# A change to a kernel

A Trainium2 kernel in raw Bass. Each change is traced through the code before it is run; then its result is given, and at the end why.

## The inputs

From the reference program:

~~~python
D_MODEL = 1024
BATCH = 1
SEQ = 512
DEPTH = 1
GRID_W = 64
CTX_LEN = 256
DN_HEADS = 4
DN_DK = 128
DN_DV = 128
DN_QK = DN_HEADS * DN_DK
DN_WIDTH = DN_HEADS * DN_DV
DN_CONV_DIM = 2 * DN_QK + DN_WIDTH
SHORT_CONV = 7
CHUNK = 64
CF_CH = 512
CF_K = 31
D_MIX = DN_WIDTH + CF_CH
OFF_Z = DN_CONV_DIM
OFF_BA = OFF_Z + DN_WIDTH
OFF_CF = OFF_BA + 4 * DN_HEADS
D_IN = OFF_CF + 2 * CF_CH
N_EXPERTS = 64
TOP_K = 6
N_GROUPS = 8
TOPK_GROUPS = 4
D_EXPERT = 256
D_SHARED = 256
ROUTED_SCALE = 2.5
MOE_BLOCK = 128
EPS = 1e-6
DEPTH_2 = 2
HEAD_DIM = 64
D_MIX_2 = D_MODEL
N_GH = 4
GROUP_W = N_GH * HEAD_DIM
IDX_HEADS = 8
IDX_DIM = 64
TOPK_MAX = 256
RET_THETA = 10000.0
GLA_DK = HEAD_DIM // 2
GLA_RANK = 16
GLA_TAU = 16.0
DIFF_DK = HEAD_DIM // 2
ROPE_THETA = 500000.0
ROPE_FRAC = 4
D_FF = 4 * D_MODEL
Q_BLOCK = 128
NEG_INF = -1e30
IN_COLS = sum(IN_SPLITS)
_drawn_inputs = setup_inputs
def setup_inputs(seed=0):
    out = dict(first_inputs(seed))
    for name, value in second_inputs(seed + 1).items():
        if name != "x":
            out[name + "_2"] = value
    return out
def setup_inputs(seed=0):
    import zlib
    import numpy as np
    out = dict(_drawn_inputs(seed))
    spreads = {}
    factors = {'c_ctx': 3.892,
     'dn_norm_g': 2.672,
     'cf_ln_g': 2.974,
     'cf_ln_b': 3.465,
     'attn_pre_g_2': 2.794,
     'attn_post_g_2': 5.723,
     'mlp_pre_g_2': 5.631,
     'mlp_post_g_2': 5.83,
     'gla_ba_2': 5.307,
     'lam_q1_2': 5.341,
     'lam_k1_2': 4.022,
     'lam_q2_2': 8.0,
     'lam_k2_2': 6.051,
     'head_norm_g_2': 5.362}
    for name, (base, spread) in spreads.items():
        noise = np.random.default_rng([zlib.crc32(name.encode()), seed]).standard_normal(out[name].shape)
        drawn = base * np.exp(spread * noise) if base else spread * noise
        out[name] = jnp.asarray(drawn.astype(out[name].dtype))
    for name, factor in factors.items():
        out[name] = (out[name] * factor).astype(out[name].dtype)
    return out
~~~

## The kernel

This version passes the check below. Parts that the changes do not touch are left out, as marked.

~~~python
from contextlib import ExitStack
import math
import numpy as np
import concourse.bass as bass
from concourse import mybir
F32 = mybir.dt.float32
I32 = mybir.dt.int32
U32 = mybir.dt.uint32
ACT = mybir.ActivationFunctionType
ALU = mybir.AluOpType
AX = mybir.AxisListType
P = 128
T = 512
NT = T // P
# ... lines 15 to 30 left out
        self.sem = nc.alloc_semaphore(name)
        ctx.sems.append(self.sem)
        self.n = self.base = 0
    def up(self, by=1):
        self.n += by
        return by
# ... lines 37 to 42 left out
        self.nc, self.banks, self.ident = nc, banks, ident
        self.turned, self.copied = Signal(ctx, nc, name + "_turned"), Signal(ctx, nc, name + "_copied")
    def pe(self, blocks):
        n = self.turned.n
        if n >= len(self.banks):
            self.nc.tensor.wait_ge(self.copied.sem, n - len(self.banks) + 1)
        for src, bank_cols in blocks:
            mm = self.nc.tensor.transpose(self.banks[n % len(self.banks)][0:src.shape[1], bank_cols], src,
                                          self.ident[0:src.shape[0], 0:src.shape[0]])
        mm.then_inc(self.turned.sem, self.turned.up())
# ... lines 53 to 56 left out
class Modulation:
# ... lines 58 to 60 left out
        self.bank, self.ones, self.out = bank, ones, out
# ... lines 62 to 79 left out
    def dve(self):
        dve = self.nc.vector
        n, w, cond, out, landed, value = self.begin()
        dve.wait_ge(landed.sem, value)
        if n % 2 == 0 and n >= 4:
            dve.wait_ge(self.reduced.sem, n // 2 - 1)
        dve.tensor_scalar(out, w[:, 0, :], cond[:, 0:1], None, ALU.mult).then_inc(self.step.sem, self.step.up())
        for k in range(1, KD):
            dve.wait_ge(self.step.sem, self.step.n)
            signal = self.step if k < KD - 1 else self.scaled
            dve.scalar_tensor_tensor(out, w[:, k, :], cond[:, k:k + 1], out, ALU.mult, ALU.add).then_inc(signal.sem, signal.up())
# ... lines 91 to 108 left out
    def pe(self):
        n = self.product
        self.product += 1
        pe = self.nc.tensor
        pe.wait_ge(self.scaled.sem, 2 * (n + 1))
        if n >= 1:
            pe.wait_ge(self.copied.sem, n)
        pe.matmul(self.bank, self.ones, self.acc[n % 2], start=True, stop=True).then_inc(self.reduced.sem, self.reduced.up())
# ... lines 117 to 145 left out
    def pe(self, bank):
        n, pe, depth, width = self.product.n, self.nc.tensor, len(self.slots), self.COLS // self.GROUPS
        w, cond = self.slots[n % depth], self.parts[n][1]
        pe.wait_ge(self.loaded[n % depth].sem, 16 * (n // depth + 1))
        if n >= 1:
            pe.wait_ge(self.copied.sem, n)
        for k in range(KD):
            for g in range(self.GROUPS):
                mm = pe.matmul(bank[32 * g:32 * g + 1, 0:width], cond[:, k:k + 1], w[:, k, g * width:(g + 1) * width],
                               start=k == 0, stop=k == KD - 1)
        mm.then_inc(self.product.sem, self.product.up())
# ... lines 157 to 178 left out
GROWS = T // GRID
CF_TAPS = 31
NTAPS = 2 * GROWS - 1
V_MOD, V_GMIX, V_C, V_CC, V_CFB, V_CONV = 0, 16, 24, 32, 40, 44
INV = 6
CH_ = 64
TILE_AT = ((0, 1, 2, 3, 4, 5), (1, 0, 5, 4, 3, 2))
AK_ID, AK_TRI, AK_BLK, AK_HALF, AK_ONE, AK_EYE = (n * P for n in (0, 1, 3, 4, 6, 7))
AK_LOWER, AK_LEVEL = AK_EYE + CH_, AK_EYE + CH_ + P
AK_COLS = AK_LEVEL + INV * P
def mixer_constants():
    c = np.zeros((P, AK_COLS), np.float32)
    i = np.arange(P)
    same = i[:, None] // 64 == i[None] // 64
    c[:, AK_ID:AK_ID + P] = np.eye(P)
    c[:, AK_TRI:AK_TRI + P] = same & (i[:, None] <= i[None])
    c[:, AK_TRI + P:AK_TRI + 2 * P] = same & (i[:, None] >= i[None])
# ... lines 196 to 202 left out
    for d in range(2):
        c[:, AK_LOWER + d * CH_:AK_LOWER + (d + 1) * CH_] = chunks(c[:, AK_TRI + d * P:AK_TRI + (d + 1) * P])
# ... lines 205 to 210 left out
def mixers(nc, X, x_in, c, ctx_in, c_ctx, w_mod, b_mod, g_mix, w_in, w_out, conv_w, a_log, dt_bias, norm_g,
           cf_w, cf_b, cf_ln_g, cf_ln_b, c_2, mod_w_2, mod_later, consts):
    pe_, act_, dve_, pool_ = nc.tensor, nc.scalar, nc.vector, nc.gpsimd
    with Scope(nc) as ctx:
        def sb(name, cols, parts=P, dt=F32):
            return ctx.enter_context(nc.sbuf_tensor(f"{name}_a", [parts, cols], dt))
        def sig(name):
            return Signal(ctx, nc, f"{name}_a")
# ... lines 219 to 222 left out
        K = sb("consts", AK_COLS)
# ... lines 224 to 227 left out
        SQ = sb("squares", 2 * TA)
# ... lines 229 to 231 left out
        VR, VC = SQ, sb("vcols", 2 * P)
        MC = sb("modcols", 32)
        S = sb("small", 512)
        NG, LG, LB = sb("norm_g", P), sb("ln_g", 512), sb("ln_b", 512)
        PS = ctx.enter_context(nc.psum_tensor("ps_a", [P, 8, 512], F32))
# ... lines 237 to 252 left out
        ident, ones = part(K, AK_ID, P), part(K, AK_ONE, P)
        tri = [part(K, AK_TRI + d * P, P) for d in range(2)]
        blk = part(K, AK_BLK, P)
        half_of = [part(K, AK_HALF + o * P, P) for o in range(2)]
        vc, vb = part(VC, 0, P), part(VC, P, P)
# ... lines 258 to 276 left out
        before = [max([m for m in range(n) if slot_of[m] == slot_of[n]], default=None) for n in range(len(tiles))]
# ... lines 278 to 293 left out
        def take():
            n = taken[0]
            taken[0] += 1
# ... lines 297 to 322 stand in the diff
            for dst, src in ((dtb, dt_bias), (alog, a_log)):
                act.dma_start(dst, src.rearrange("(a d) h -> a (d h)", a=1).to_broadcast([P, 8])).then_inc(ld_bc.sem, ld_bc.up(16))
# ... lines 325 to 331 stand in the diff
        def cond_act():
            act_.wait_ge(vec_cols.sem, 1)
            act_.activation(cse2, vb[:, CB2:CB2 + 8], ACT.Exp, scale=-1.0)
            act_.activation(cse, vc[:, V_C:V_C + 16], ACT.Exp, scale=-1.0).then_inc(silu_e.sem, silu_e.up())
        def cond_dve():
            dve_.memset(PS[:, 4:8, 0:P], 0.0).then_inc(ps_zero.sem, ps_zero.up())
            dve_.wait_ge(vec_turned.sem, 1)
            dve_.tensor_copy(VC[:, 0:P + CB2 + 8], PS[:, 0, 0:P + CB2 + 8]).then_inc(vec_cols.sem, vec_cols.up())
            dve_.wait_ge(silu_e.sem, 1)
            dve_.tensor_scalar(cse_all, cse_all, 1.0, None, ALU.add).then_inc(own_v.sem, own_v.up())
            dve_.wait_ge(own_v.sem, own_v.n)
            dve_.reciprocal(cse_all, cse_all).then_inc(own_v.sem, own_v.up())
            dve_.wait_ge(own_v.sem, own_v.n)
            dve_.tensor_tensor(csc, cse, vc[:, V_C:V_C + 16], ALU.mult).then_inc(silu.sem, silu.up())
            dve_.tensor_tensor(csc2, cse2, vb[:, CB2:CB2 + 8], ALU.mult).then_inc(silu.sem, silu.up())
        mod_mm, mod_rows, mod_turned, mod_cols = sig("mod_mm"), sig("mod_rows"), sig("mod_turned"), sig("mod_cols")
        MR = part(CFO, 8 * T, NT * 512)
        def mod_pe():
# ... lines 350 to 357 left out
            for t in range(4):
                pe_.wait_ge(mod_rows.sem, t + 1)
                mm = pe_.transpose(PS[:, 1, t * P:t * P + 98], MR[0:98, t * P:(t + 1) * P], ident[0:98, 0:98])
# ... lines 361 to 374 left out
        xturn = Turn(nc, ctx, "xturn_a", [PS[:, b, :] for b in (6, 7)], ident)
        cturn = Turn(nc, ctx, "cturn_a", [PS[:, b, :] for b in (4, 5)], ident)
        def square_act():
            act_.wait_ge(ld_ctx.sem, 16)
            act_.wait_ge(ld_x.sem, 16)
# ... lines 380 to 494 left out
        def ba_turn_pe():
            pe_.wait_ge(ba_row.sem, 1)
            for half in range(2):
                mm = pe_.transpose(PS[:, 1, half * P:half * P + 80], BAR[0:80, half * P:(half + 1) * P], ident[0:80, 0:80])
# ... lines 499 to 551 left out
        tturn = Turn(nc, ctx, "tturn_a", [PS[:, b, :] for b in (4, 5, 6, 7)], ident)
# ... lines 553 to 560 left out
        def l2_act():
            for n in range(2):
                for m in range(4 * n, 4 * n + 4):
                    act_.wait_ge(l_mm.sem, m + 1)
                    _, pieces, bank = vec_of(m)
                    for j, (a, b) in enumerate(pieces):
# ... lines 567 to 575 left out
        def turned_kv_act():
            for t in range(NTA):
                for dst_ in (ktok, vtok):
# ... lines 579 to 584 stand in the diff
                pe_.wait_ge(l_sq.sem, m + 1)
                if m >= 2:
                    pe_.wait_ge(l_ev.sem, 2 * (m - 1) if m < 6 else m + 3)
                for j, (a, b) in enumerate(pieces):
                    mm = pe_.matmul(PS[:, bank + j, 0:b - a], ones, sqb[m][:, a:b], start=True, stop=True)
# ... lines 590 to 605 left out
        def gates_dve():
            dve_.wait_ge(ba_ev.sem, 2 + NTA)
            dve_.wait_ge(ld_bc.sem, 16 * N_BC)
# ... lines 609 to 697 left out
        def mask(first):
            return K[:, first:first + P].rearrange("p (d o w) -> p d o w", d=2, o=1).to_broadcast([P, 2, 4, CH_])
# ... lines 700 to 737 left out
        def turn_pe(s):
# ... lines 739 to 743 left out
            for h in range(4):
                for d in range(2):
                    for c in range(2):
                        mm = pe_.matmul(PS[rows(c), UB, sq64(d, h)], mt_of(s, d)[rows(c), sq64(0, h)], ident[rows(c), rows(c)], start=True, stop=True)
# ... lines 748 to 934 left out
        def setup_dve(s):
# ... lines 936 to 946 left out
            eye = K[:, AK_EYE:AK_EYE + CH_].rearrange("p (d h w) -> p d h w", d=1, h=1).to_broadcast([P, 2, 4, CH_])
# ... lines 948 to 960 left out
        def first_dve(s, l, d):
            dve_.wait_ge(t1_mm[d].sem, (INV - 1) * s + l)
            at = AK_LEVEL + l * P + d * CH_
            low = K[:, at:at + CH_].rearrange("p (o w) -> p o w", o=1).to_broadcast([P, 4, CH_])
# ... lines 965 to 989 left out
        def out_dve(s, n):
            dve_.wait_ge(o_mm.sem, 2 * (s - NCT) + n + 1)
            for d in range(2):
# ... lines 993 to 996 left out
                    dve_.tensor_tensor(x, x, PS[rows(c), OB, :], ALU.add).then_inc(o_ev.sem, o_ev.up())
                else:
# ... lines 999 to 1004 stand in the diff
                if old:
                    decay_dve(s, 0)
# ... lines 1007 to 1040 left out
        cfturn = Turn(nc, ctx, "cfturn_a", [PS[:, b, :] for b in (2, 3)], ident)
# ... lines 1042 to 1076 left out
        cturn_h = Turn(nc, ctx, "cheads_a", [PS[:, b, :] for b in (0, 1)], ident)
        dturn_h = Turn(nc, ctx, "dheads_a", [PS[:, b, :] for b in (6, 7)], ident)
# ... lines 1079 to 1099 left out
        def heads_dve():
# ... lines 1101 to 1107 left out
            dve_.wait_ge(ld_gate.sem, 32)
# ... lines 1109 to 1129 left out
        def heads_pool():
            early, late = osum[:, 4:12], osum.rearrange("p (t h) -> p t h", h=4)[:, 0:NT:3, :]
            for n, r in enumerate((early, late)):
# ... lines 1133 to 1160 left out
                mm.then_inc(w_mm.sem, w_mm.up())
        block = ctx.enter_context(nc.Block())
        @block.sync
# ... lines 1164 to 1169 stand in the diff
                    sp.wait_ge(z_mm.sem, NT)
                    for m in range(1, later.tiles):
# ... lines 1172 to 1178 left out
            for dst, src in ((GB, mod_later[0:D]), (GBB, b_mod[2 * D:3 * D])):
                sp.dma_start(dst[:, :], src.rearrange("(a n) -> a n", a=1).to_broadcast([P, D])).then_inc(ld_gate.sem, ld_gate.up(16))
# ... lines 1181 to 1202 left out
        def _(act):
            loads_act(act)
# ... lines 1205 to 1224 left out
        def _(dve):
            cond_dve()
# ... lines 1227 to 1247 left out
BK_ID, BK_STRICT, BK_ONES, BK_TOK, BK_IOTA = 0, P, 2 * P, 3 * P, 3 * P + NT
BK_GLOWER, BK_ELOWER, BK_STEPS = BK_IOTA + P, BK_IOTA + P + 64, BK_IOTA + P + 128
BK_EARLY, BK_FIRST, BK_DEST = BK_STEPS + 4, BK_STEPS + 4 + NE, BK_STEPS + 5 + NE
BK_COLS = BK_DEST + NT * TOP6
# ... lines 1252 to 1271 left out
def moe(nc, X, mod, b_mod, g_ffn, router_w, router_bias, w_gate, w_up, w_down, s_gate, s_up, s_down,
        g_final, consts):
    pe_, act_, dve_, pool_ = nc.tensor, nc.scalar, nc.vector, nc.gpsimd
    h_rows = nc.dram_tensor("h_rows", [T, D], F32).ap()
    y_rows = nc.dram_tensor("y_rows", [T * 8, D], F32).ap()
    with Scope(nc) as ctx:
        def sb(name, cols, parts=P, dt=F32):
            return ctx.enter_context(nc.sbuf_tensor(f"{name}_m", [parts, cols], dt))
        def sig(name):
            return Signal(ctx, nc, f"{name}_m")
# ... lines 1282 to 1289 left out
        K = sb("consts", BK_COLS)
        VR, VC, MC = sb("vrows", P), sb("vcols", 64), sb("modcols", 16)
        S = sb("small", 64)
# ... lines 1293 to 1311 left out
        PS = ctx.enter_context(nc.psum_tensor("ps_m", [P, 8, 512], F32))
# ... lines 1313 to 1317 left out
        ident, strict, ones = K[:, BK_ID:BK_ID + P], K[:, BK_STRICT:BK_STRICT + P], K[:, BK_ONES:BK_ONES + P]
# ... lines 1319 to 1327 left out
        ld_const, ld_vec, ld_row, ld_rw, ld_sh = (sig(n) for n in ("ld_const", "ld_vec", "ld_row", "ld_rw", "ld_sh"))
        w_loaded = [sig(f"w_loaded{r}") for r in range(W_SLOTS)]
        dn_loaded = [sig(f"dn_loaded{r}") for r in range(W_SLOTS)]
        vec_turned, vec_cols, mod_cols, gb_ready = sig("vec_turned"), sig("vec_cols"), sig("mod_cols"), sig("gb_ready")
        def vec_pe():
            pe_.wait_ge(ld_const.sem, 16)
            pe_.wait_ge(ld_vec.sem, 16 * 3)
            pe_.transpose(PS[:, 0, 0:40], VR[0:40, :], ident[0:40, 0:40]).then_inc(vec_turned.sem, vec_turned.up())
        def mod_dve():
            dve_.wait_ge(vec_turned.sem, 1)
            dve_.tensor_copy(VC[:, 0:40], PS[:, 0, 0:40]).then_inc(vec_cols.sem, vec_cols.up())
            dve_.wait_ge(vec_cols.sem, 1)
            dve_.tensor_tensor(MC[:, :], VC[:, 24:40], VC[:, 0:16], ALU.add).then_inc(own_v.sem, own_v.up())
            dve_.wait_ge(own_v.sem, own_v.n)
            dve_.scalar_tensor_tensor(MC[:, 8:16], MC[:, 8:16], 1.0, VC[:, 16:24], ALU.add, ALU.mult).then_inc(mod_cols.sem, mod_cols.up())
        def gate_dve():
            dve_.wait_ge(ld_row.sem, 16 * 3)
# ... lines 1345 to 1391 left out
        def router_dve():
# ... lines 1393 to 1441 left out
            for t in range(NT):
                V.tensor_tensor_scan(t2[:, t * NE:(t + 1) * NE], ones[:, 0:NE], t1[:, t * NE:(t + 1) * NE], 0.0, ALU.mult, ALU.add).then_inc(own_v.sem, own_v.up())
# ... lines 1444 to 1450 left out
        cnt, above_n, ties, rank, big, cap, base, tmp, extra, nob, upto, jump, before = [CB[0:NE, n:n + 1] for n in range(13)]
        order_p = PS[:, 6, 64:64 + NE]
        base_row, cap_row, jump_row = [RS[:, n * NE:(n + 1) * NE].rearrange("p (o e) -> p o e", o=1).to_broadcast([P, NT, NE]) for n in range(3)]
        def ranks_dve():
# ... lines 1455 to 1466 left out
            V.tensor_scalar(OR[0:NE, :], iota[0:NE, 0:NE], rank, K[0:NE, BK_TOK:BK_TOK + 1], ALU.is_equal, ALU.mult).then_inc(ro_rank.sem, ro_rank.up())
# ... lines 1468 to 1471 left out
            V.tensor_scalar(extra, cnt, cap, K[0:NE, BK_FIRST:BK_FIRST + 1], ALU.subtract, ALU.subtract).then_inc(own_v.sem, own_v.up())
            step()
            V.tensor_scalar(JK[0:NE, 0:4], K[0:NE, BK_STEPS:BK_STEPS + 4], extra, 0.0, ALU.is_lt, ALU.add, accum_out=nob).then_inc(ro_nob.sem, ro_nob.up())
# ... lines 1475 to 1481 left out
            V.tensor_scalar(M2[0:NE, 0:NE], ident[0:NE, 0:NE], base, None, ALU.mult).then_inc(own_v.sem, own_v.up())
            V.tensor_scalar(M2[0:NE, NE:2 * NE], ident[0:NE, 0:NE], cap, None, ALU.mult).then_inc(own_v.sem, own_v.up())
# ... lines 1484 to 1493 left out
            V.tensor_scalar(M2[0:NE, 2 * NE:3 * NE], ident[0:NE, 0:NE], jump, None, ALU.mult).then_inc(ro_rows.sem, ro_rows.up())
# ... lines 1495 to 1588 left out
        def ranks_pe():
            pe_.wait_ge(ro_rank.sem, 1)
            pe_.matmul(order_p, ones[0:NE, :], OR[0:NE, :], start=True, stop=True).then_inc(ro_order.sem, ro_order.up())
# ... lines 1592 to 1594 left out
            pe_.matmul(PS[:, 7, 0:3 * NE + N_OVER + 1], ones[0:NE, :], M2[0:NE, :], start=True, stop=True).then_inc(ro_spread.sem, ro_spread.up())
# ... lines 1596 to 1925 left out
        def diag_dve():
            dve_.wait_ge(sd_mm.sem, 2 * NT)
            for t in range(NT):
                for k in range(N_PE):
                    dve_.tensor_scalar(diag[t][k], ident, WK[:, t * 8 + k:t * 8 + k + 1], None, ALU.mult).then_inc(diags.sem, diags.up())
# ... lines 1931 to 1943 left out
        def combine_dve():
            dve_.wait_ge(sd_ev.sem, 2 * NT)
            dve_.wait_ge(ld_row.sem, 16 * 3)
# ... lines 1947 to 1981 left out
        def _(sp):
            def cols(w, a, b):
                return w.rearrange("(k p) n -> p k n", p=P)[:, :, a:b]
            sp.dma_start(K[:, :], consts).then_inc(ld_const.sem, ld_const.up(16))
            sp.dma_start(VR[0:16, :], b_mod[3 * D:5 * D].rearrange("(r p) -> r p", p=P)).then_inc(ld_vec.sem, ld_vec.up(16))
            sp.dma_start(VR[16:24, :], g_ffn.rearrange("(r p) -> r p", p=P)).then_inc(ld_vec.sem, ld_vec.up(16))
            sp.dma_start(VR[24:40, :], mod[0:2 * D].rearrange("(r p) -> r p", p=P)).then_inc(ld_vec.sem, ld_vec.up(16))
# ... lines 1989 to 2070 left out
LEVELS = 6
K_ID, K_MASK, K_D = 0, P, P + LEVELS * P
K_INV = K_D + L2_HEADS * T
K_NEG = K_INV + NFREQ
K_ONE = K_NEG + P
K_COLS = K_ONE + P
def layer_constants():
    c = np.zeros((P, K_COLS), np.float32)
    i = np.arange(P)
    c[:, K_ID:K_ID + P] = np.eye(P)
    for l in range(LEVELS):
        blk, half = i >> (l + 1), (i >> l) & 1
        c[:, K_MASK + l * P:K_MASK + (l + 1) * P] = (blk[:, None] == blk[None]) & (half[:, None] != half[None])
# ... lines 2084 to 2092 left out
    for o, half, theta in ((0, 32, 10000.0), (32, 8, 500000.0)):
        e = (-np.arange(half, dtype=f32) / f32(half)).astype(f32)
        c[:, K_INV + o:K_INV + o + half] = np.power(f32(theta), e)
# ... lines 2096 to 2098 left out
R_MODB, R_MOD, R_PRE1, R_PRE2, R_C, R_BA, R_HN, R_ALL = 0, 32, 64, 72, 80, 88, 89, 97
NAMES = ("mod_b", "post1_g", "post2_g", "pre1_g", "pre2_g", "w_in", "wa2", "ba", "lq1", "lk1", "lq2", "lk2", "hn_g", "w_out", "w1", "w2")
def layers(nc, X, x_out, c_2, positions, mods, next_mod_w, params, consts):
    pe_, act_, dve_, pool_ = nc.tensor, nc.scalar, nc.vector, nc.gpsimd
    NL = len(params)
    with Scope(nc) as ctx:
# ... lines 2105 to 2107 left out
        def sig(name):
            signals.append(Signal(ctx, nc, f"{name}_l"))
            return signals[-1]
# ... lines 2111 to 2115 left out
        K = sb("consts", K_COLS)
        GR = sb("gates", D)
        CS = sb("cossin", 2 * NT * NFREQ)
        VR = sb("vrows", P)
        VC = sb("vcols", R_ALL)
        MC = sb("modcols", 32)
        GL = sb("gla", 3 * T)
        S = sb("small", 304)
        WA = sb("wa2", P)
        LR = sb("lamrows", P)
        RS = sb("ropework", 256)
        POS = sb("pos", NT, dt=I32)
        PS = ctx.enter_context(nc.psum_tensor("ps_l", [P, 8, 512], F32))
# ... lines 2129 to 2140 left out
        ident = K[:, K_ID:K_ID + P]
        dtab = K[:, K_D:K_D + 4 * T].rearrange("p (h q) -> p h q", h=4)
        ones = K[0:1, K_ONE:K_ONE + P]
# ... lines 2144 to 2151 left out
        lam = S[:, 88:92]
# ... lines 2153 to 2176 left out
        tiles = [t for p in params for t in tiles_of(p)]
# ... lines 2178 to 2191 left out
        def product(out, lhsT, rhs, start, stop, **group):
            mm = pe_.matmul(out, lhsT, rhs, start=start, stop=stop, **group)
            if owed[0]:
# ... lines 2195 to 2212 stand in the diff
            o = (2 + 3 * g) * D
            add, by = gate_parts
            for dst, row in ((GR[:, :], mod[o:o + D]), (add, p["mod_b"][o:o + D]), (by, p[("post1_g", "post2_g")[g]])):
                sp.dma_start(dst, row.rearrange("(a n) -> a n", a=1).to_broadcast([P, D])).then_inc(ld_gate.sem, ld_gate.up(16))
        DOWN_BANK = {"1": 6, "2": 0, "3": 1, "6": 4, "5": 3, "7": 2, "4": 5}
        DOWN_OUT = ("11", "u2", "u4", "12", "u3", "22", "21")
        down_added = sig("down_added")
        y_half = [K[:, K_MASK:K_MASK + 4 * 512].rearrange("p (t n) -> p t n", t=NT),
                  AR[:, 8 * T:12 * T].rearrange("p (t n) -> p t n", t=NT)]
        def down_at(which, q):
            return 7 * q + DOWN_OUT.index(which) + 1
# ... lines 2224 to 2239 stand in the diff
                dve_.tensor_tensor_reduce(LR[0:1, n * 64:n * 64 + 32], LR[0:1, n * 64:n * 64 + 32], LR[0:1, n * 64 + 32:n * 64 + 64],
                                          1.0, 0.0, ALU.mult, ALU.add, lam[0:1, n:n + 1]).then_inc(lam_s.sem, lam_s.up())
        def lam_act(l):
            act_.wait_ge(lam_s.sem, 2 * (l + 1))
            act_.activation(lam[0:1, 0:2], lam[0:1, 0:2], ACT.Exp).then_inc(lam_e.sem, lam_e.up())
        def lam_row_dve(l):
            lam_init = lam_inits[l]
            dve_.wait_ge(lam_e.sem, l + 1)
            dve_.tensor_tensor(lam[0:1, 2:3], lam[0:1, 1:2], lam[0:1, 0:1], ALU.subtract).then_inc(own_v.sem, own_v.up())
            dve_.wait_ge(own_v.sem, own_v.n)
            dve_.tensor_scalar(lam[0:1, 2:3], lam[0:1, 2:3], -lam_init, None, ALU.add).then_inc(lam_row.sem, lam_row.up())
# ... lines 2251 to 2266 stand in the diff
        def cond_dve():
            dve_.memset(ones_col, 1.0).then_inc(silu.sem, silu.up())
            dve_.wait_ge(silu_e.sem, 1)
            dve_.tensor_scalar(cse, cse, 1.0, None, ALU.add).then_inc(own_v.sem, own_v.up())
            dve_.wait_ge(own_v.sem, own_v.n)
            dve_.reciprocal(cse, cse).then_inc(own_v.sem, own_v.up())
            dve_.wait_ge(own_v.sem, own_v.n)
            dve_.tensor_tensor(csc, cse, VC[:, R_C:R_C + 8], ALU.mult).then_inc(silu.sem, silu.up())
        def gate_dve(n):
            dve_.wait_ge(ld_gate.sem, N_GATE * (n + 1))
# ... lines 2277 to 2283 left out
        C2 = float(np.float32(np.round((TWO_PI - C1) * 2 ** 20) / 2 ** 20))
        C3 = float(TWO_PI - C1 - C2)
# ... lines 2286 to 2292 stand in the diff
            for t in range(NT):
                dve_.tensor_scalar(sinv[:, t, :], K[:, K_INV:K_INV + NFREQ], posf[:, t:t + 1], None, ALU.mult).then_inc(own_v.sem, own_v.up())
            dve_.wait_ge(own_v.sem, own_v.n)
            turns = cos_all
            dve_.tensor_scalar(turns, sin_all, 1.0 / TWO_PI, MAGIC, ALU.mult, ALU.add).then_inc(own_v.sem, own_v.up())
            dve_.wait_ge(own_v.sem, own_v.n)
            dve_.tensor_scalar(turns, turns, MAGIC, None, ALU.subtract).then_inc(own_v.sem, own_v.up())
            dve_.wait_ge(own_v.sem, own_v.n)
            for c in (C1, C2, C3):
                dve_.scalar_tensor_tensor(sin_all, turns, -c, sin_all, ALU.mult, ALU.add).then_inc(own_v.sem, own_v.up())
                dve_.wait_ge(own_v.sem, own_v.n)
            dve_.tensor_scalar(cos_all, sin_all, float(np.pi / 2), -TWO_PI, ALU.is_gt, ALU.mult).then_inc(own_v.sem, own_v.up())
            dve_.wait_ge(own_v.sem, own_v.n)
            dve_.scalar_tensor_tensor(cos_all, sin_all, float(np.pi / 2), cos_all, ALU.add, ALU.add).then_inc(own_v.sem, own_v.up())
            dve_.wait_ge(own_v.sem, own_v.n)
            dve_.tensor_scalar(cos_all, cos_all, TOP, -TOP, ALU.min, ALU.max).then_inc(ang_ready.sem, ang_ready.up())
            dve_.tensor_scalar(sin_all, sin_all, TOP, -TOP, ALU.min, ALU.max).then_inc(ang_ready.sem, ang_ready.up())
# ... lines 2310 to 2313 left out
        class Normed:
# ... lines 2315 to 2329 left out
            def dve(self, t):
                dve_.wait_ge(self.rs.sem, self.rs.at(t + 1))
                dve_.tensor_scalar(xn[:, t, :], x3[:, t, :], rs_n[:, t:t + 1], None, ALU.mult).then_inc(self.xn.sem, self.xn.up())
            def pe(self, t):
                pe_.wait_ge(self.xn.sem, self.xn.at(t + 1))
                for half in range(2):
                    for k in range(4):
                        c = (4 * half + k) * P
                        mm = pe_.transpose(PS[:, 2 * t + half, k * P:(k + 1) * P], xn[:, t, c:c + P], ident)
                    mm.then_inc(self.turned.sem, self.turned.up())
            def low_act(self, t):
                act_.wait_ge(mod_cols.sem, mod_cols.at(2))
                act_.wait_ge(self.turned.sem, self.turned.at(2 * t + 1))
                for k in range(4):
                    act_.activation(hT[:, k, t * P:(t + 1) * P], PS[:, 2 * t, k * P:(k + 1) * P], ACT.Identity,
                                    scale=MC[:, self.scale + k:self.scale + k + 1], bias=MC[:, self.shift + k:self.shift + k + 1]).then_inc(self.low.sem, self.low.up())
# ... lines 2346 to 2379 left out
            def dve(self, t):
                dve_.wait_ge(self.rs.sem, self.rs.at(t + 1))
                for half in range(2):
                    c = slice(half * 512, (half + 1) * 512)
                    dve_.scalar_tensor_tensor(xn[:, t, c], PS[:, 2 * t + half, :], rs_b[:, t:t + 1], GR[:, c], ALU.mult, ALU.mult).then_inc(own_v.sem, own_v.up())
                dve_.wait_ge(own_v.sem, own_v.n)
                dve_.tensor_tensor(x3[:, t, :], x3[:, t, :], xn[:, t, :], ALU.add).then_inc(self.added.sem, self.added.up())
# ... lines 2387 to 2395 left out
            def dve(self, t):
                dve_.wait_ge(self.rs.sem, self.rs.at(t + 1))
                for half in range(2):
                    c = slice(half * 512, (half + 1) * 512)
                    dve_.scalar_tensor_tensor(xn[:, t, c], y_half[half][:, t, :], rs_b[:, t:t + 1], GR[:, c], ALU.mult, ALU.mult).then_inc(own_v.sem, own_v.up())
                dve_.wait_ge(own_v.sem, own_v.n)
                dve_.tensor_tensor(x3[:, t, :], x3[:, t, :], xn[:, t, :], ALU.add).then_inc(self.added.sem, self.added.up())
        norm1, norm2 = Normed("n1", 8, 0), Normed("n2", 24, 16)
# ... lines 2404 to 2418 left out
        def filler():
            w = None
            for n, (kind, s, t) in enumerate(FILL):
# ... lines 2422 to 2701 left out
        def low_pe():
            pe_.wait_ge(low_copied.sem, low_copied.at(1))
            pe_.matmul(PS[:, 6, :], WA[0:16, :], bT[0:16, :], start=True, stop=True).then_inc(low_mm.sem, low_mm.up())
# ... lines 2705 to 2707 left out
        def low_act():
            act_.wait_ge(low_mm.sem, low_mm.at(1))
            act_.activation(bT, PS[:, 6, :], ACT.Abs, bias=VC[:, R_BA:R_BA + 1]).then_inc(low_abs.sem, low_abs.up())
            act_.wait_ge(low_abs.sem, low_abs.n)
            act_.activation(bT, bT, ACT.Exp, scale=-1.0).then_inc(own_a.sem, own_a.up())
            act_.wait_ge(own_a.sem, own_a.n)
            act_.activation(bT, bT, ACT.Ln, bias=1.0).then_inc(log_a.sem, log_a.up())
        def decay_dve():
            dve_.wait_ge(low_abs.sem, low_abs.at(1))
            dve_.tensor_scalar(slog, PS[:, 6, :], VC[:, R_BA:R_BA + 1], 0.0, ALU.add, ALU.min).then_inc(own_v.sem, own_v.up())
# ... lines 2718 to 2723 left out
            for c in range(T // CH):
                dve_.tensor_tensor_scan(bT[:, c * CH:(c + 1) * CH], K[:, K_ONE:K_ONE + CH], slog[:, c * CH:(c + 1) * CH], 0.0, ALU.mult, ALU.add).then_inc(b_ready.sem, b_ready.up())
# ... lines 2726 to 2880 left out
        def diff_combine_dve(n):
# ... lines 2882 to 2888 left out
            dve_.tensor_scalar(c, c, sumc[:, 2 * h:2 * h + 1], lam[:, 3:4], ALU.mult, ALU.mult).then_inc(own_v.sem, own_v.up())
# ... lines 2890 to 2950 left out
        def y_turn_act(k):
            bank = yturn.bank(act_)
            act_.activation(hT[:, k, :], bank, ACT.Copy, scale=VC[:, R_HN + k:R_HN + k + 1]).then_inc(yturn.copied.sem, yturn.copied.up())
# ... lines 2954 to 3136 left out
        def out_parts():
            w = take()
            for n, (t, half) in enumerate(PARTS):
# ... lines 3140 to 3158 left out
        def out_begin_pe(t):
            for half in range(2):
                pe_.matmul(PS[:, 2 * t + half, :], ident, part_of(t, half), start=True, stop=False)
# ... lines 3162 to 3170 left out
        down_mm = {x: sig("down_p" + x) for x in DOWN_BANK}
# ... lines 3172 to 3182 left out
        def down_bank(x):
            return PS[:, DOWN_BANK[x], :].rearrange("p (u n) -> p u n", u=2)
        def down_group(x, i, stationary, moving):
            for p in range(PAIRS_IN):
                for u in range(2):
                    mm = product(PS[:, DOWN_BANK[x], u * HT2:(u + 1) * HT2], stationary[:, p, u * P:(u + 1) * P], moving[:, p, :],
# ... lines 3189 to 3268 left out
        def down_dve(l):
            down_tokens_dve(l, 0)
            for i in range(2 * DG):
# ... lines 3272 to 3277 left out
                if i == DG:
                    gate_dve(2 * l + 1)
                    if l + 1 < NL:
                        lam_first_dve(l + 1)
                        lam_row_dve(l + 1)
# ... lines 3283 to 3299 stand in the diff
            turn_first_pe(0)
            first_pe(2, 0)
# ... lines 3302 to 3426 left out
                down_tail_pe(l)
        def scalar_front(l):
# ... lines 3429 to 3439 stand in the diff
                norm1.squares(0, back2.added, back2.added.at(1))
                back2.half_squares(2, 1)
                back2.half_squares(3, 1)
                norm1.squares(1, back2.added, back2.added.at(2))
                norm1.low_act(0)
                norm1.squares(2, back2.added, back2.added.at(3))
                norm1.low_act(1)
                norm1.squares(3, back2.added, back2.added.at(4))
            first_act(0, 0)
            first_act(0, 1)
            norm1.low_act(2)
            norm1.low_act(3)
# ... lines 3452 to 3461 left out
        def scalar_attention(l):
# ... lines 3463 to 3488 left out
            low_act()
# ... lines 3490 to 3524 left out
            norm2.low_act(0)
            norm2.squares(2, back1.added, back1.added.at(3))
            back1.squares(3)
            norm2.low_act(1)
            norm2.low_act(2)
            norm2.squares(3, back1.added, back1.added.at(4))
        def scalar_mlp(l):
# ... lines 3532 to 3540 left out
            if l + 1 == NL:
                for t in range(NT):
# ... lines 3543 to 3560 stand in the diff
                down_out_dve("22", 1)
                back2.dve(0)
# ... lines 3563 to 3566 left out
                for t in range(2):
                    norm1.dve(t)
                back2.dve(2)
                norm1.high_dve(0)
                back2.dve(3)
                norm1.dve(2)
                norm1.high_dve(1)
                norm1.dve(3)
            norm1.high_dve(2)
            norm1.high_dve(3)
# ... lines 3577 to 3583 left out
        def vector_attention(l):
            dve_.wait_ge(ld_const.sem, 16 * (l + 1))
# ... lines 3586 to 3657 left out
        def gpsimd_front(l):
            if l == 0:
                pool_.memset(minus_half, -0.5).then_inc(own_g.sem, own_g.up())
                pool_.wait_ge(own_g.sem, 1)
                for t in range(NT):
                    norm1.pool(t)
            else:
                back2.pool(0)
                back2.pool(1)
                norm1.pool(0)
                back2.pool(2)
                back2.pool(3)
                for t in range(1, NT):
                    norm1.pool(t)
# ... lines 3672 to 3686 left out
        def gpsimd_mlp(l):
# ... lines 3688 to 3690 left out
                for n in range(2 * nxt.tiles):
                    nxt.load(n)
            else:
# ... lines 3694 to 3707 stand in the diff
                if l >= 1 and r == 2:
                    sp.wait_ge(back2.added.sem, NT * l)
                    gate_sp(sp, l, 0)
                    sp.dma_start(K[:, K_MASK:K_INV], consts[:, K_MASK:K_INV]).then_inc(ld_const.sem, ld_const.up(16))
                if r == W1_FIRST + 11:
                    sp.wait_ge(back1.added.sem, NT * (l + 1))
                    sp.wait_ge(m_ready.sem, 4 * PAIRS * (l + 1))
                    gate_sp(sp, l, 1)
# ... lines 3716 to 3721 stand in the diff
            sp.wait_ge(stored.sem, 16 * NT)
        closing = (back2.mm, back2.sq, back2.sum, back2.rs, back2.added, down_added, down_s, down_t, down_part, *down_mm.values())
        for l in range(NL):
# ... lines 3725 to 3744 left out
def program(nc, a, out, consts_a, consts_b, consts_c):
    with ExitStack() as ctx:
# ... lines 3747 to 3756 left out
        params = [dict(zip(NAMES, [a[name + "_2"][l] for name in (
            "mod_b", "attn_post_g", "mlp_post_g", "attn_pre_g", "mlp_pre_g", "w_in", "gla_wa2", "gla_ba",
            "lam_q1", "lam_k1", "lam_q2", "lam_k2", "head_norm_g", "w_out", "mlp_w1", "mlp_w2")])) for l in range(2)]
        layers(nc, X, out[0], a["c_2"][0], a["positions_2"][0], (mod_later[4 * D:], mod_next), a["mod_w_2"][1], params, consts_c)
# ... lines 3761 to 3771 left out
~~~

## The check

Each version is built for the chip and then run in the instruction-level simulator with its race detector on. The run must end, and the outputs must be finite and agree with the reference within bounds. A version can fail by a data race, a semaphore race, a deadlock, NaN or inf, wrong values, a read of memory that it has not written, or a refusal by the build. The simulator fills memory that was never written with NaN and refuses most reads of bytes that still belong to an earlier tile.

## Change 1, to the kernel above

~~~diff
--- before.py
+++ after.py
@@ -297,26 +297,26 @@
             owed[0] = n > w_used.n
             pe_.wait_ge(w_loaded[slot_of[n]].sem, 16 * loads_of(n))
             return slot(n)
-        ld_const, ld_x, ld_ctx, ld_vec, ld_gate, ld_bc = (sig(n) for n in ("ld_const", "ld_x", "ld_ctx", "ld_vec", "ld_gate", "ld_bc"))
+        ld_ident, ld_const, ld_x, ld_ctx, ld_vec, ld_gate, ld_bc = (sig(n) for n in ("ld_ident", "ld_const", "ld_x", "ld_ctx", "ld_vec", "ld_gate", "ld_bc"))
         stored = sig("stored")
         N_VEC, N_BC = 6 + TAPS + 2, 5
         CB2 = NTAPS * 4
         dtb, alog = S[:, 48:56], S[:, 56:64]
         def loads_sp(sp):
-            sp.dma_start(K[:, :], consts).then_inc(ld_const.sem, ld_const.up(16))
+            sp.dma_start(K[:, AK_ID:AK_TRI], consts[:, AK_ID:AK_TRI]).then_inc(ld_ident.sem, ld_ident.up(16))
             sp.dma_start(x3, x_in.rearrange("(t p) d -> p t d", p=P)).then_inc(ld_x.sem, ld_x.up(16))
             sp.dma_start(c3, ctx_in.rearrange("(t p) d -> p t d", p=P)).then_inc(ld_ctx.sem, ld_ctx.up(16))
+        def loads_act(act):
             def vec(r, src):
                 n = src.shape[0] // P
-                sp.dma_start(VR[r % P:r % P + n, r // P * P:r // P * P + P], src.rearrange("(r p) -> r p", p=P)).then_inc(ld_vec.sem, ld_vec.up(16))
+                act.dma_start(VR[r % P:r % P + n, r // P * P:r // P * P + P], src.rearrange("(r p) -> r p", p=P)).then_inc(ld_vec.sem, ld_vec.up(16))
             for r, src in ((V_MOD, b_mod[0:D]), (V_MOD + 8, b_mod[D:2 * D]), (V_GMIX, g_mix), (V_C, c), (V_CC, c_ctx), (V_CFB, cf_b)):
                 vec(r, src)
             for j in range(TAPS):
                 vec(V_CONV + 12 * j, conv_w[j, :])
             j0 = CF_TAPS // 2 - (GROWS - 1)
-            sp.dma_start(VR[0:NTAPS * 4, P:2 * P], cf_w[j0:j0 + NTAPS, :].rearrange("j (r p) -> (j r) p", p=P)).then_inc(ld_vec.sem, ld_vec.up(16))
+            act.dma_start(VR[0:NTAPS * 4, P:2 * P], cf_w[j0:j0 + NTAPS, :].rearrange("j (r p) -> (j r) p", p=P)).then_inc(ld_vec.sem, ld_vec.up(16))
             vec(P + CB2, c_2)
-        def loads_act(act):
             for dst, src in ((NG, norm_g), (LG, cf_ln_g), (LB, cf_ln_b)):
                 n = src.shape[0]
                 act.dma_start(dst[:, :], src.rearrange("(a n) -> a n", a=1).to_broadcast([P, n])).then_inc(ld_bc.sem, ld_bc.up(16))
@@ -325,7 +325,7 @@
         vec_turned, vec_cols, silu_e, silu = sig("vec_turned"), sig("vec_cols"), sig("silu_e"), sig("silu")
         ps_zero = sig("ps_zero")
         def cond_pe():
-            pe_.wait_ge(ld_const.sem, 16)
+            pe_.wait_ge(ld_ident.sem, 16)
             pe_.wait_ge(ld_vec.sem, 16 * N_VEC)
             pe_.transpose(PS[:, 0, 0:P], VR[:, 0:P], ident)
             pe_.transpose(PS[:, 0, P:P + CB2 + 8], VR[0:CB2 + 8, P:2 * P], ident[0:CB2 + 8, 0:CB2 + 8]).then_inc(vec_turned.sem, vec_turned.up())
@@ -579,6 +579,7 @@
                     bank = tturn.bank(act_)
                     act_.activation(dst_[:, t, :], bank, ACT.Copy).then_inc(tturn.copied.sem, tturn.copied.up())
         def l2_pe():
+            pe_.wait_ge(ld_const.sem, 16)
             pe_.wait_ge(p_ev.sem, copies(11))
             for m in range(8):
                 _, pieces, bank = vec_of(m)
@@ -999,6 +1000,7 @@
                     visited.add((t, c))
                     dve_.tensor_copy(x, PS[rows(c), OB, :]).then_inc(o_ev.sem, o_ev.up())
         def delta_dve():
+            dve_.wait_ge(ld_const.sem, 16)
             dve_.memset(ST[:, :], 0.0).then_inc(s_zero.sem, s_zero.up())
             for s in range(-1, NTA):
                 new, old = s + 1 <= LAST, s >= 0
@@ -1164,6 +1166,8 @@
         def _(sp):
             loads_sp(sp)
             for n in range(len(tiles)):
+                if n == 4:
+                    sp.dma_start(K[:, AK_TRI:AK_COLS], consts[:, AK_TRI:AK_COLS]).then_inc(ld_const.sem, ld_const.up(16))
                 if n == len(tiles) - 2:
                     sp.wait_ge(w_used.sem, 10)
                     later.load(sp, 0)
@@ -2195,18 +2199,20 @@
                 owed[0] -= 1
                 mm.then_inc(w_used.sem, w_used.up())
             return mm
-        ld_const, ld_pos, ld_vec, ld_row, ld_gate = (sig(n) for n in ("ld_const", "ld_pos", "ld_vec", "ld_row", "ld_gate"))
+        ld_ident, ld_angle, ld_const, ld_pos, ld_vec, ld_row, ld_gate = (sig(n) for n in ("ld_ident", "ld_angle", "ld_const", "ld_pos", "ld_vec", "ld_row", "ld_gate"))
         stored = sig("stored")
         N_VEC, N_ROW, N_GATE = 16 * 9, 16 * 5, 16 * 3
+        def rows_sp(sp, l):
+            p = params[l]
+            for n, row in enumerate((p["lq1"], p["lk1"], p["lq2"], p["lk2"])):
+                sp.dma_start(LR[0:1, n * 32:(n + 1) * 32], row.rearrange("(a n) -> a n", a=1)).then_inc(ld_row.sem, ld_row.up(16))
+            sp.dma_start(WA[0:16, :], p["wa2"]).then_inc(ld_row.sem, ld_row.up(16))
         def vectors_sp(sp, l):
             p, mod = params[l], mods[l]
             for r0, src in ((R_MODB, p["mod_b"][0:2 * D]), (R_MODB + 16, p["mod_b"][3 * D:5 * D]), (R_MOD, mod[0:2 * D]), (R_MOD + 16, mod[3 * D:5 * D]),
                             (R_PRE1, p["pre1_g"]), (R_PRE2, p["pre2_g"]), (R_C, c_2), (R_BA, p["ba"]), (R_HN, p["hn_g"])):
                 n = src.shape[0] // P
                 sp.dma_start(VR[r0:r0 + n, :], src.rearrange("(r p) -> r p", p=P)).then_inc(ld_vec.sem, ld_vec.up(16))
-            for n, row in enumerate((p["lq1"], p["lk1"], p["lq2"], p["lk2"])):
-                sp.dma_start(LR[0:1, n * 32:(n + 1) * 32], row.rearrange("(a n) -> a n", a=1)).then_inc(ld_row.sem, ld_row.up(16))
-            sp.dma_start(WA[0:16, :], p["wa2"]).then_inc(ld_row.sem, ld_row.up(16))
         gate_parts = (spare[:, 0:D], spare[:, D:2 * D])
         def gate_sp(sp, l, g):
             p, mod = params[l], mods[l]
@@ -2224,16 +2230,17 @@
         vec_turned, vec_cols, silu_e, silu = sig("vec_turned"), sig("vec_cols"), sig("silu_e"), sig("silu")
         mod_cols, gates_ready = sig("mod_cols"), sig("gates_ready")
         lam_s, lam_e, lam_row, lam_mm, lam_ready = sig("lam_s"), sig("lam_e"), sig("lam_row"), sig("lam_mm"), sig("lam_ready")
+        VEC_BANK, LAM_BANK = (6, 7), (7, DOWN_BANK["2"])
         def vectors_pe(l):
-            if l == 0:
-                pe_.wait_ge(ld_const.sem, 16)
-            else:
+            if l:
                 pe_.wait_ge(down_added.sem, down_added.at(down_at("11", 1)))
             pe_.wait_ge(ld_vec.sem, N_VEC * (l + 1))
-            vec_bank, lam_bank = (2, 3) if l == 0 else (7, DOWN_BANK["2"])
-            pe_.transpose(PS[:, vec_bank, 0:R_ALL], VR[0:R_ALL, :], ident[0:R_ALL, 0:R_ALL]).then_inc(vec_turned.sem, vec_turned.up())
+            pe_.transpose(PS[:, VEC_BANK[l], 0:R_ALL], VR[0:R_ALL, :], ident[0:R_ALL, 0:R_ALL]).then_inc(vec_turned.sem, vec_turned.up())
+        def lam_pe(l):
+            if l == 0:
+                pe_.wait_ge(ld_angle.sem, 16)
             pe_.wait_ge(lam_row.sem, l + 1)
-            pe_.matmul(PS[:, lam_bank, 0:1], ones, lam[0:1, 2:3], start=True, stop=True).then_inc(lam_mm.sem, lam_mm.up())
+            pe_.matmul(PS[:, LAM_BANK[l], 0:1], ones, lam[0:1, 2:3], start=True, stop=True).then_inc(lam_mm.sem, lam_mm.up())
         def lam_first_dve(l):
             dve_.wait_ge(ld_row.sem, N_ROW * (l + 1))
             for n in range(2):
@@ -2251,16 +2258,16 @@
         lam_inits = [0.8 - 0.6 * float(np.exp(-0.3 * l)) for l in range(NL)]
         def vectors_dve(l):
             dve_.wait_ge(vec_turned.sem, l + 1)
-            vec_bank, lam_bank = (2, 3) if l == 0 else (7, DOWN_BANK["2"])
-            dve_.tensor_copy(VC[:, :], PS[:, vec_bank, 0:R_ALL]).then_inc(vec_cols.sem, vec_cols.up())
+            dve_.tensor_copy(VC[:, :], PS[:, VEC_BANK[l], 0:R_ALL]).then_inc(vec_cols.sem, vec_cols.up())
             dve_.wait_ge(vec_cols.sem, l + 1)
             dve_.tensor_tensor(MC[:, :], VC[:, R_MOD:R_MOD + 32], VC[:, R_MODB:R_MODB + 32], ALU.add).then_inc(own_v.sem, own_v.up())
             dve_.wait_ge(own_v.sem, own_v.n)
             for sc, g in ((8, R_PRE1), (24, R_PRE2)):
                 dve_.scalar_tensor_tensor(MC[:, sc:sc + 8], MC[:, sc:sc + 8], 1.0, VC[:, g:g + 8], ALU.add, ALU.mult).then_inc(mod_cols.sem, mod_cols.up())
             dve_.tensor_scalar(VC[:, R_HN + 6:R_HN + 8], VC[:, R_HN + 6:R_HN + 8], 1.0 - lam_inits[l], None, ALU.mult).then_inc(own_v.sem, own_v.up())
+        def lam_dve(l):
             dve_.wait_ge(lam_mm.sem, l + 1)
-            dve_.tensor_copy(lam[:, 3:4], PS[:, lam_bank, 0:1]).then_inc(lam_ready.sem, lam_ready.up())
+            dve_.tensor_copy(lam[:, 3:4], PS[:, LAM_BANK[l], 0:1]).then_inc(lam_ready.sem, lam_ready.up())
         def cond_act():
             act_.wait_ge(vec_cols.sem, 1)
             act_.activation(cse, VC[:, R_C:R_C + 8], ACT.Exp, scale=-1.0).then_inc(silu_e.sem, silu_e.up())
@@ -2286,7 +2293,7 @@
         MAGIC = 1.5 * 2 ** 23
         TOP = 3.1415925
         def trig_dve():
-            dve_.wait_ge(ld_const.sem, 16)
+            dve_.wait_ge(ld_angle.sem, 16)
             dve_.wait_ge(ld_pos.sem, 16)
             dve_.tensor_copy(posf, POS[:, :]).then_inc(own_v.sem, own_v.up())
             dve_.wait_ge(own_v.sem, own_v.n)
@@ -3283,17 +3290,25 @@
             for which in ("11", "u2", "u4"):
                 down_out_dve(which, 1)
         def tensor_front(l):
-            vectors_pe(l)
-            if l:
+            if l == 0:
+                pe_.wait_ge(ld_ident.sem, 16)
+                norm1.pe(0)
+                vectors_pe(0)
+                norm1.pe(1)
+            else:
+                vectors_pe(l)
+                lam_pe(l)
                 down_tail_pe(l - 1)
                 pe_.wait_ge(lam_ready.sem, l + 1)
-            norm1.pe(0)
-            if l == 0:
-                pe_.wait_ge(lam_ready.sem, l + 1)
-            norm1.pe(1)
+                norm1.pe(0)
+                norm1.pe(1)
             first_pe(0, 0)
             first_pe(0, 1)
             norm1.pe(2)
+            if l == 0:
+                lam_pe(0)
+                pe_.wait_ge(vec_cols.sem, 1)
+                pe_.wait_ge(lam_ready.sem, 1)
             norm1.pe(3)
             first_pe(1, 0)
             first_pe(1, 1)
@@ -3429,11 +3444,11 @@
             if l == 0:
                 for t in range(NT):
                     norm1.squares(t)
+                norm1.low_act(0)
+                norm1.low_act(1)
                 lam_act(0)
                 cond_act()
                 trig_act()
-                norm1.low_act(0)
-                norm1.low_act(1)
             else:
                 back2.half_squares(0, 1)
                 back2.half_squares(1, 1)
@@ -3543,18 +3558,22 @@
                     back2.half_squares(t, 1)
         def vector_front(l):
             if l == 0:
-                lam_first_dve(0)
-                trig_dve()
-                lam_row_dve(0)
-                for t in range(NT):
-                    norm1.dve(t)
+                norm1.dve(0)
+                norm1.dve(1)
                 vectors_dve(0)
-                cond_dve()
                 norm1.high_dve(0)
                 norm1.high_dve(1)
+                lam_first_dve(0)
+                norm1.dve(2)
+                norm1.dve(3)
+                lam_row_dve(0)
+                trig_dve()
+                cond_dve()
+                lam_dve(0)
             else:
                 down_out_dve("12", 1)
                 vectors_dve(l)
+                lam_dve(l)
                 back2.sums(0)
                 back2.sums(1)
                 down_out_dve("u3", 1)
@@ -3694,14 +3713,17 @@
                 for t in range(NT):
                     back2.pool(t)
         def sync_program(sp):
-            sp.dma_start(POS[:, :], positions.rearrange("(t p) -> p t", p=P), allow_slow_non_contiguous=True).then_inc(ld_pos.sem, ld_pos.up(16))
-            sp.dma_start(K[:, :], consts).then_inc(ld_const.sem, ld_const.up(16))
+            sp.dma_start(K[:, K_ID:K_MASK], consts[:, K_ID:K_MASK]).then_inc(ld_ident.sem, ld_ident.up(16))
+            vectors_sp(sp, 0)
             for n in range(len(tiles)):
                 l, r = n // PER, n % PER
                 if n == 1:
-                    vectors_sp(sp, 0)
+                    rows_sp(sp, 0)
+                    sp.dma_start(POS[:, :], positions.rearrange("(t p) -> p t", p=P), allow_slow_non_contiguous=True).then_inc(ld_pos.sem, ld_pos.up(16))
+                    sp.dma_start(K[:, K_INV:K_COLS], consts[:, K_INV:K_COLS]).then_inc(ld_angle.sem, ld_angle.up(16))
                 if n == RING:
                     gate_sp(sp, 0, 0)
+                    sp.dma_start(K[:, K_MASK:K_INV], consts[:, K_MASK:K_INV]).then_inc(ld_const.sem, ld_const.up(16))
                 if n >= RING:
                     sp.wait_ge(w_used.sem, n - RING + 1)
                 sp.dma_start(slot(n), tiles[n]).then_inc(w_loaded[n % RING].sem, w_loaded[n % RING].up(16))
@@ -3716,6 +3738,7 @@
                 if r == 22 and l + 1 < NL:
                     nxt.wait_stored(sp)
                     vectors_sp(sp, l + 1)
+                    rows_sp(sp, l + 1)
             for t in range(NT):
                 sp.wait_ge(back2.added.sem, NT * (NL - 1) + t + 1)
                 sp.dma_start(x_out[t * P:(t + 1) * P, :], x3[:, t, :]).then_inc(stored.sem, stored.up(16))
~~~

### Trace

1. Hunks in order.
- Mixers, loads: `ld_const` splits into `ld_ident` (K columns AK_ID to AK_TRI) and `ld_const` (the rest). The VR loads move from the sync queue to the ACT queue.
- `cond_pe` waits on `ld_ident`. `l2_pe` and `delta_dve` gain a wait for `ld_const` 16. The sync loop loads the rest of K at n == 4.
- Layers: `ld_ident`, `ld_angle`, `ld_const`. `rows_sp` is split out of `vectors_sp`.
- `vectors_pe/lam_pe` and `vectors_dve/lam_dve` split. Layer 0 banks change from (2, 3) to (6, 7).
- `trig_dve` waits on `ld_angle`. `tensor_front`, `scalar_front` and `vector_front` are reordered for l == 0.
- `sync_program`: three partial loads of K, with POS and rows at n == 1. `rows_sp` is added at r == 22.

2. VR loads on ACT. Do counts still match `N_VEC = 6 + TAPS + 2`? Six sources, TAPS conv rows, one cf_w block and one c_2 give that number, each adding 16. ACT may issue plain DMAs. The broadcasts keep `ld_bc` and its five. `loads_act(act)` heads the ACT program, so nothing there waits first.

3. VR is SQ, the squares scratch. Could `square_act` overwrite a vector row before its transpose? Its printed waits are on `ld_ctx` and `ld_x`; the rest of its body is left out. The old queue issued x and context before the vectors, so their arrival alone never protected VR. Moving the vectors to ACT makes the loads no later in relation to those waits. No new access is visible here.

4. Mixers K. `cond_pe` reads VR and ident, and columns 0 to 127 are in the first load. `ident` is exactly AK_ID to AK_ID + P. `l2_pe` reads `ones` at AK_ONE, behind its new wait. `first_dve` reads AK_LEVEL and `setup_dve` reads AK_EYE; both belong to the delta work, behind the wait in `delta_dve`. The gate products with `tri` and `blk` are in omitted lines, so whether any precedes `l2_pe` is not visible.

5. Can the n == 4 load never be issued? Only deltas and norms wait on it, and `l2_pe` first waits `copies(11)`, which needs later tiles anyway. Any earlier tile wait concerns products that need ident only on the printed lines. No cycle is visible.

6. Layers K. The three slices ID–MASK, MASK–INV and INV–COLS tile K without overlap. `ident` is behind `ld_ident` at the head of `tensor_front(0)`, before `norm1.pe(0)`. `trig_dve` reads K_INV after `ld_angle`; `decay_dve` reads K_ONE later on the same engine. `lam_pe(0)` waits `ld_angle` before `ones`.

7. Does a PE or Pool reader of the masks lose cover, since the old PE wait on `ld_const` covered all K? The masks are overwritten through `y_half` and reloaded at l >= 1, r == 2. A layer 1 reader therefore already needed order beyond the initial wait. `vector_attention` has `dve_.wait_ge(ld_const.sem, 16 * (l + 1))`: 16 after the load at n == RING, 32 after the reload. Counts agree.

8. PSUM, layer 0. `norm1.pe(t)` writes banks 2t and 2t + 1. PE order: banks 0, 1; the vectors into 6; banks 2, 3; first(0,0), first(0,1); banks 4, 5; lambda into 7; then `wait_ge(vec_cols.sem, 1)` and `wait_ge(lam_ready.sem, 1)`; banks 6, 7. The DVE copy of bank 6 increments `vec_cols` and the copy of bank 7 increments `lam_ready`, so both reads end before `norm1.pe(3)` writes.

9. Could `first_pe(0, ·)` use bank 6 or 7? Its body is omitted. In the old order `norm1.pe(2)` and `norm1.pe(3)` followed it, and their printed body waits only on `xn`, which says nothing about evacuating a first product. Outputs in banks 4 to 7 would have been overwritten there, so the first products stay in 0 to 3.

10. Deadlock, layer 0.
- DVE: dve 0, 1 need only row statistics; `vectors_dve` needs `vec_turned`; high 0, 1 need `turned`.
- PE supplies these after xn 0 and 1 and `ld_vec`.
- ACT: four squares, low 0, 1 (need `mod_cols` 2), `lam_act` (needs `lam_s` 2 from `lam_first_dve`), `cond_act`, `trig_act`.
- DVE then runs `lam_first_dve`, dve 2, 3, `lam_row_dve` (needs `lam_e` from `lam_act`), `trig_dve`, `cond_dve` (needs `silu_e`), `lam_dve`.
- `lam_dve` needs `lam_mm`, after PE's first products and pe 2, which need xn 2, issued earlier. `cond_act` precedes `trig_act`, so `silu_e` does not wait on the angles. High 2, 3 follow `lam_dve`, and pe(3) needs only `lam_ready`. No ring.

11. Sync order: ident, nine vectors (9·16 = N_VEC), tile 0, then rows (five, N_ROW = 80), POS and angles at n == 1, before any ring wait. At r == 22 of layer 0, `vectors_sp` then `rows_sp` issue the same transfers in the same order. `ld_row` reaches 160 for layer 1.

12. DVE read after write of MC. `high_dve(0)` now directly follows `vectors_dve(0)`, whose last writes are `MC[:, sc:sc + 8]` incrementing `mod_cols`. Formerly `cond_dve` with its `own_v` waits stood between. The Trainium skill's Vector page says the drain does not make a same-engine read after write safe. The old `own_v` waits could have hidden a missing wait; now `high_dve` needs its own. Its body is left out. Its sibling `low_act` opens with `act_.wait_ge(mod_cols.sem, mod_cols.at(2))`; whether `high_dve` does the same cannot be settled from the printed lines. This remains the open risk.

13. `high_dve(0)` may now run before squares 2 and 3 finish. Does their scratch overlap hT tile 0? In the l >= 1 order, squares(2) follows `norm1.low_act(0)` on ACT, so that scratch cannot cover the hT columns of tile 0 that `low_act(0)` finished, and likely not those of `high_dve(0)`. `norm1.dve(2)` writes only `xn[:, 2, :]`, apart from tiles 0 and 1.

14. Trig after the norms: its printed operands are POS, K_INV, posf, sin_all and cos_all, with `own_v` waits between dependent steps. `lam_row_dve` writes `lam[0:1, 2:3]` and `lam_dve` writes `lam[:, 3:4]`, which are disjoint. Layer 1 keeps vectors then lambda back to back on PE and DVE, in banks 7 and 0 as before.

15. Weighing. Every printed new access has an ordering line. The riskiest printed one, bank 6 reused by `norm1.pe(3)`, closes at `pe_.wait_ge(vec_cols.sem, 1)`. Among the places that rest on omitted lines are the MC wait in `high_dve` (a race if absent) and the placement of the mixer gate products relative to `l2_pe`. No printed line shows a fault, so the forecast is a pass, with a race on MC as the main alternative.

Verdict before the run: it passes the check (chance of passing: 74 in 100).

### Result

The version passed the check. It also gave the right result on a Trainium2 chip.

## Why change 1 passed

A near version failed with a data race:

~~~text
RaceCondition: Single-core race (core 0)
READ(consts_l) without proper synchronization with prior op WRITE(consts_l) that updates ld_ident_l to 16, but this READ only waited on ld_ident_l >= 0 since its last clear or decrement (523 increments before that are not counted). The prior op is SDMA packets on HWDGE queue of SP (qSPDynamicHW) engines 0,1,2,3,4,5,6,7,8,9,10,11,12,13,14,15 (#254 on engine 0).
Prior Instruction I-22054 :  SP DMACopy out=[dt.float32@consts_l_set:[[3240, 128], [1, 128]]] in=[dt.float32@consts_layer_set:[[3240, 128], [1, 128]]] queue=qSPDynamicHW mode=Copy oob_is_err=True cce_op=AluOpType.bypass single_packet=False ant_dge_precooked=True  update:S[ld_ident_l]+=16
[cut]
~~~

From that version to this one:

~~~diff
--- before.py
+++ after.py
@@ -2233,7 +2233,5 @@
         VEC_BANK, LAM_BANK = (6, 7), (7, DOWN_BANK["2"])
         def vectors_pe(l):
-            if l == 0:
-                pe_.wait_ge(ld_ident.sem, 16)
-            else:
+            if l:
                 pe_.wait_ge(down_added.sem, down_added.at(down_at("11", 1)))
             pe_.wait_ge(ld_vec.sem, N_VEC * (l + 1))
@@ -3294,4 +3292,5 @@
         def tensor_front(l):
             if l == 0:
+                pe_.wait_ge(ld_ident.sem, 16)
                 norm1.pe(0)
                 vectors_pe(0)
~~~

The easiest place to break is the reorder of layer 0 on the tensor engine: `norm1.pe(0)` now comes before `vectors_pe(0)`. Its transposes take `ident`, which is `K[:, K_ID:K_ID + P]`, and its own printed wait is only on `self.xn`. That count says the normed rows are ready and says nothing about the DMA of `consts`.

The passing version puts `pe_.wait_ge(ld_ident.sem, 16)` first in `tensor_front`, so the full increment of `dma_start(K[:, K_ID:K_MASK], ...)` comes before any transpose.

The near version kept that wait inside `vectors_pe`, after `norm1.pe(0)`. Its message names the prior write as I-22054, a 128-column copy into `consts_l` that raises `ld_ident_l` to 16, and a read that waited only for 0. The reader is cut from the message, but `norm1.pe(0)` is all that stands between the two places of that wait, so it is a transpose there.

The deciding rule is from the DMA page of the Trainium skill: only the full 16 means all data landed. The message applies it.

Bank 6 is safe too: `vec_cols` is awaited before `norm1.pe(3)` writes it.

The trace in hindsight. Step 6 decided it: it places `ident` "behind `ld_ident` at the head of `tensor_front(0)`, before `norm1.pe(0)`", the very line in which the near version differs. Step 15 ranked bank 6 as the riskiest instead.

Step 12 is false in "whose last writes are `MC[:, sc:sc + 8]`": the last write of `vectors_dve` is the `tensor_scalar` on `VC[:, R_HN + 6:R_HN + 8]`, raising `own_v`. Step 5 is false in "`l2_pe` first waits `copies(11)`": the change puts `pe_.wait_ge(ld_const.sem, 16)` ahead of that wait. Step 10 is false in "pe(3) needs only `lam_ready`": the printed lines also make it wait for `vec_cols` and for its own `xn` count.

Steps 3, 4, 9, 12 and 13 rested on left-out lines or inference. The pass settles, for the simulator's checks, the doubts about `high_dve` and the mixer gate products; neither is a fault here. The chip's right result is one run.

To carry over. When a reorder moves an engine's first reader of a loaded constant ahead of the function that held the load's wait, check that the wait moves ahead of that reader as well.
